# Bookkeeping of the adaLN column sums done on the Vector engine, and the loading of Q and K tiles for attention

A Trainium2 kernel in Tile, reviewed for correctness before it was run.

## The reference

~~~python
import math
import jax, jax.numpy as jnp
from jax import lax
import numpy as np
D_MODEL = 1024
BATCH = 1
SEQ = 1024
DEPTH = 2
GRID_W = 64
CTX_LEN = 256
MIX_WIDTH = D_MODEL
F_GROUPS = 4
F_CH = MIX_WIDTH // 2 // F_GROUPS
F_WIDTH = F_GROUPS * F_CH
H_DIFF = 4
DH = MIX_WIDTH // 2 // H_DIFF // 2
DV = 2 * DH
QK_WIDTH = H_DIFF * 2 * DH
ATT_WIDTH = H_DIFF * DV
F0 = 0
Q0 = F0 + F_WIDTH
K0 = Q0 + QK_WIDTH
V0 = K0 + QK_WIDTH
G0 = V0 + ATT_WIDTH
EVEN_IN = G0 + MIX_WIDTH
CONV_WIDTH = MIX_WIDTH
CONV_K = 3
ODD_IN = 4 * CONV_WIDTH
N_EVEN = (DEPTH + 1) // 2
N_ODD = DEPTH // 2
ROPE_BASE = 10000.0
Q_BLOCK = 128
EPS = 1e-6
ATTN_SCALE = DH ** -0.5
kernel_name = "hybrid_fourier_diffattn_shortconv_dit"
def rms_norm(x, g):
    x32 = x.astype(jnp.float32)
    y = x32 * lax.rsqrt(jnp.mean(x32 * x32, axis=-1, keepdims=True) + EPS)
    return (y * g.astype(jnp.float32)).astype(x.dtype)
def ada_params(cvec, w, b):
    m = jax.nn.silu(cvec) @ w + b
    return jnp.split(m, 3, axis=-1)
def modulate(x, g, shift, scale):
    return rms_norm(x, g) * (1.0 + scale) + shift
def need_ctx_after(i):
    return any(j % 2 == 0 for j in range(i + 1, DEPTH))
def lambda_init_fn(layer_idx):
    return 0.8 - 0.6 * math.exp(-0.3 * layer_idx)
def axial_rope_tables(rows):
    pos_r = jnp.repeat(jnp.arange(rows, dtype=jnp.float32), GRID_W)
    pos_c = jnp.tile(jnp.arange(GRID_W, dtype=jnp.float32), rows)
    half = DH // 2
    freqs = ROPE_BASE ** (-jnp.arange(0, half, 2, dtype=jnp.float32) / half)
    ang_r = pos_r[:, None] * freqs
    ang_c = pos_c[:, None] * freqs
    return (jnp.cos(ang_r), jnp.sin(ang_r), jnp.cos(ang_c), jnp.sin(ang_c))
def _rotate(x, cos, sin):
    x1, x2 = jnp.split(x, 2, axis=-1)
    return jnp.concatenate([x1 * cos - x2 * sin, x1 * sin + x2 * cos], axis=-1)
def apply_axial_rope(x, tabs):
    cos_r, sin_r, cos_c, sin_c = [t[None, :, None, None, :].astype(x.dtype) for t in tabs]
    xr, xc = jnp.split(x, 2, axis=-1)
    return jnp.concatenate([_rotate(xr, cos_r, sin_r), _rotate(xc, cos_c, sin_c)], axis=-1)
def fourier_mix(u):
    b, n, _ = u.shape
    u32 = u.reshape(b, n, F_GROUPS, F_CH).astype(jnp.float32)
    f = jnp.fft.fftn(u32, axes=(1, 3), norm="ortho").real
    return f.reshape(b, n, F_WIDTH).astype(u.dtype)
def split_kv(kv, k_g):
    b, n, _ = kv.shape
    k = rms_norm(kv[..., :QK_WIDTH].reshape(b, n, H_DIFF, 2, DH), k_g)
    v = kv[..., QK_WIDTH:].reshape(b, n, H_DIFF, DV)
    return k, v
def split_qkv(proj, q_g, k_g):
    b, n, _ = proj.shape
    q = rms_norm(proj[..., Q0:K0].reshape(b, n, H_DIFF, 2, DH), q_g)
    k, v = split_kv(proj[..., K0:G0], k_g)
    return q, k, v
def diff_attention(q, k, v, lam):
    b, n = q.shape[:2]
    nblk = n // Q_BLOCK
    qb = q.reshape(b, nblk, Q_BLOCK, H_DIFF, 2, DH).swapaxes(0, 1)
    def one_block(qblk):
        s = jnp.einsum('bqhmd,bkhmd->bhmqk', qblk, k,
                       preferred_element_type=jnp.float32) * ATTN_SCALE
        p = jax.nn.softmax(s, axis=-1)
        a = p[:, :, 0] - lam * p[:, :, 1]
        return jnp.einsum('bhqk,bkhv->bqhv', a.astype(v.dtype), v)
    o = lax.map(one_block, qb)
    return o.swapaxes(0, 1).reshape(b, n, H_DIFF, DV)
def even_output(proj, attn_o, subln_g, lam_init, w_out):
    b, n, _ = proj.shape
    fo = fourier_mix(proj[..., F0:Q0])
    ao = (rms_norm(attn_o, subln_g) * (1.0 - lam_init)).reshape(b, n, ATT_WIDTH)
    y = jnp.concatenate([fo, ao], axis=-1) * jax.nn.silu(proj[..., G0:])
    return y @ w_out
def short_conv_mixer(proj, conv_w, w_out):
    bg, cg, xt, g = jnp.split(proj, 4, axis=-1)
    u = cg * xt
    n = u.shape[1]
    pad = CONV_K // 2
    up = jnp.pad(u, ((0, 0), (pad, pad), (0, 0)))
    conv = sum(conv_w[t] * up[:, t:t + n] for t in range(CONV_K))
    return (bg * conv * jax.nn.silu(g)) @ w_out
def setup_inputs(seed: int = 0) -> dict:
    key = jax.random.key(seed)
    ks = jax.random.split(key, 20)
    f32 = jnp.float32
    D = D_MODEL
    nrm = lambda k, shape, s: (jax.random.normal(k, shape, f32) * s)
    return {
        "x": nrm(ks[0], (BATCH, SEQ, D), 1.0),
        "c": nrm(ks[1], (BATCH, D), 1.0),
        "ctx": nrm(ks[2], (BATCH, CTX_LEN, D), 1.0),
        "c_ctx": nrm(ks[3], (D,), 1.0),
        "norm_g": 1.0 + nrm(ks[4], (DEPTH, D), 0.02),
        "ada_w": nrm(ks[5], (DEPTH, D, 3 * D), D ** -0.5),
        "ada_b": nrm(ks[6], (DEPTH, 3 * D), 0.01),
        "even_w_in": nrm(ks[7], (N_EVEN, D, EVEN_IN), D ** -0.5),
        "even_q_norm": 1.0 + nrm(ks[8], (N_EVEN, DH), 0.02),
        "even_k_norm": 1.0 + nrm(ks[9], (N_EVEN, DH), 0.02),
        "even_lambda_q1": nrm(ks[10], (N_EVEN, DH), 0.1),
        "even_lambda_k1": nrm(ks[11], (N_EVEN, DH), 0.1),
        "even_lambda_q2": nrm(ks[12], (N_EVEN, DH), 0.1),
        "even_lambda_k2": nrm(ks[13], (N_EVEN, DH), 0.1),
        "even_subln": 1.0 + nrm(ks[14], (N_EVEN, DV), 0.02),
        "even_w_out": nrm(ks[15], (N_EVEN, MIX_WIDTH, D), MIX_WIDTH ** -0.5),
        "odd_w_in": nrm(ks[16], (N_ODD, D, ODD_IN), D ** -0.5),
        "odd_conv_w": nrm(ks[17], (N_ODD, CONV_K, CONV_WIDTH), CONV_K ** -0.5),
        "odd_w_out": nrm(ks[18], (N_ODD, CONV_WIDTH, D), CONV_WIDTH ** -0.5),
    }
def reference(x, c, ctx, c_ctx, norm_g, ada_w, ada_b, even_w_in, even_q_norm, even_k_norm,
              even_lambda_q1, even_lambda_k1, even_lambda_q2, even_lambda_k2, even_subln,
              even_w_out, odd_w_in, odd_conv_w, odd_w_out):
    n = x.shape[1]
    ROWS = n // GRID_W
    tabs = axial_rope_tables(ROWS)
    x_lat = x
    x_ctx = ctx
    for i in range(DEPTH):
        ctx_out = need_ctx_after(i)
        shift, scale, gate = ada_params(c, ada_w[i], ada_b[i])
        shift_c, scale_c, gate_c = ada_params(c_ctx, ada_w[i], ada_b[i])
        h = modulate(x_lat, norm_g[i], shift[:, None, :], scale[:, None, :])
        if i % 2 == 0:
            e = i // 2
            w_in = even_w_in[e]
            lam_init = lambda_init_fn(i)
            lam = (jnp.exp(jnp.sum(even_lambda_q1[e].astype(jnp.float32) * even_lambda_k1[e].astype(jnp.float32)))
                   - jnp.exp(jnp.sum(even_lambda_q2[e].astype(jnp.float32) * even_lambda_k2[e].astype(jnp.float32)))
                   + lam_init)
            hc = modulate(x_ctx, norm_g[i], shift_c, scale_c)
            if ctx_out:
                proj_c = hc @ w_in
                qc, kc, vc = split_qkv(proj_c, even_q_norm[e], even_k_norm[e])
                oc = diff_attention(qc, kc, vc, lam)
                yc = even_output(proj_c, oc, even_subln[e], lam_init, even_w_out[e])
            else:
                kc, vc = split_kv(hc @ w_in[:, K0:G0], even_k_norm[e])
            proj = h @ w_in
            q, k, v = split_qkv(proj, even_q_norm[e], even_k_norm[e])
            q = apply_axial_rope(q, tabs)
            k = apply_axial_rope(k, tabs)
            k_all = jnp.concatenate([kc, k], axis=1)
            v_all = jnp.concatenate([vc, v], axis=1)
            o = diff_attention(q, k_all, v_all, lam)
            y = even_output(proj, o, even_subln[e], lam_init, even_w_out[e])
        else:
            o_i = i // 2
            y = short_conv_mixer(h @ odd_w_in[o_i], odd_conv_w[o_i], odd_w_out[o_i])
            if ctx_out:
                hc = modulate(x_ctx, norm_g[i], shift_c, scale_c)
                yc = short_conv_mixer(hc @ odd_w_in[o_i], odd_conv_w[o_i], odd_w_out[o_i])
        x_lat = x_lat + gate[:, None, :] * y
        if ctx_out:
            x_ctx = x_ctx + gate_c * yc
    return x_lat
_drawn_inputs = setup_inputs
def setup_inputs(seed=0):
    import zlib
    import numpy as np
    out = dict(_drawn_inputs(seed))
    spreads = {}
    factors = {'even_q_norm': 8.0,
     'even_k_norm': 8.0,
     'even_lambda_q1': 8.0,
     'even_lambda_q2': 3.592,
     'even_subln': 7.583}
    for name, (base, spread) in spreads.items():
        noise = np.random.default_rng([zlib.crc32(name.encode()), seed]).standard_normal(out[name].shape)
        drawn = base * np.exp(spread * noise) if base else spread * noise
        out[name] = __import__('jax').numpy.asarray(drawn.astype(out[name].dtype))
    for name, factor in factors.items():
        out[name] = (out[name] * factor).astype(out[name].dtype)
    return out
~~~

## The kernel before

This version gave wrong values:

~~~text
output 0 (1, 1024, 1024): relative error 2.445e-01 (under 2e-2 is asked for); farthest at (0, 549, 634): 2.352529525756836 for -9.434578895568848
~~~

Parts that the change does not touch are left out, as marked.

~~~python
from contextlib import ExitStack
import numpy as np
import concourse.bass as bass
import concourse.tile as tile
from concourse import mybir
F32 = mybir.dt.float32
F32R = mybir.dt.float32r
AF = mybir.ActivationFunctionType
ALU = mybir.AluOpType
AX = mybir.AxisListType
PSUM = bass.MemoryType.PSUM
ENG = mybir.EngineType
MANUAL = {ENG.PE, ENG.DVE, ENG.Activation, ENG.Pool}
P = 128
D = 1024
DV = 128
T = 1024
TC = 256
KT = 8
NTC = TC // P
NK = NTC + T // P
NKEY = NK * P
NH = 4
EPS = 1e-6
LAM0 = 0.2
NB = 512
POOLK = 256
S_C, S_G, S_B, S_CW, S_SUB, S_QG, S_KG, S_L = 0, 16, 32, 80, 104, 105, 169, 233
S_N = 489
def block_kernel(tc, A):
# ... lines 31 to 33 left out
    def opn(name, side="left", space=None):
# ... lines 35 to 37 left out
        cm = tc.tile_pool(**kw)
# ... lines 39 to 51 left out
    small = const.tile([P, S_N], F32, name="small")
    nc.sync.dma_start(out=small, in_=A["small"])
    cst = const.tile([P, 2 + P], F32, name="cst")
    nc.sync.dma_start(out=cst, in_=A["cst"])
    sel, ident = cst[:, 0:2], cst[:, 2:2 + P]
    ones = const.tile([P, P], F32, name="ones")
    nc.vector.memset(ones, 1.0)
    mhalf = const.tile([P, 8], F32, name="mhalf")
    nc.vector.memset(mhalf, -0.5)
    ones_dv = const.tile([P, 1], F32, name="ones_dv")
    nc.vector.memset(ones_dv, 1.0 / P)
    xs = [[None] * KT for _ in range(2)]
    def load_x(half):
        for k in range(KT):
            t = hp.tile([P, NB], F32, name="xt", tag="h", bufs=33)
            nc.sync.dma_start(out=t, in_=A["xT"][k, :, half * NB:(half + 1) * NB])
            xs[half][k] = t
    cs = const.tile([P, KT, 32], F32, name="cs")
# ... lines 70 to 72 left out
    shiftc = [const.tile([P, KT, 2], F32, name=f"shift{L}") for L in range(2)]
    sc = [const.tile([P, KT, 2], F32, name=f"sc{L}") for L in range(2)]
    gate = [const.tile([P, KT], F32, name=f"gate{L}") for L in range(2)]
    bias1 = const.tile([P, 2, KT], F32, name="bias1")
# ... lines 77 to 79 left out
    def ada_load(L, j):
        ts = []
        for q in range(2):
            t = adap.tile([P, 4, NB], F32, name="ada_raw", bufs=3)
            nc.sync.dma_start(out=t, in_=A["ada"][L, j, q])
            ts.append(t)
        return ts
    def ada_half(ps, ts, kk):
        for i in range(4):
            nc.tensor.matmul(ps[32 * i:32 * i + 32, :], lhsT=cs[:, i + 4 * kk, :], rhs=ts[kk][:, i, :],
                             start=kk == 0, stop=kk == 1)
    def ada_mul(L, j, ts=None):
        ts = ts or ada_load(L, j)
        ps = pst.tile([P, NB], F32, name="ps_ada", tag="t", bufs=2)
# ... lines 94 to 96 left out
    def ada_ev(ps):
        ev = post.tile([P, NB], F32, name="ada_ev", tag="o", bufs=4)
        nc.scalar.copy(out=ev, in_=ps)
        return ev
    def ada_col(L, j, ev):
        ps2 = pst.tile([P, 8], F32, name="ps_col", tag="t", bufs=2)
# ... lines 103 to 105 left out
    def ada_use(L, j, p3):
        n = p3.shape[2]
        bb = S_B + 24 * L
        if j < 4:
            ks = slice(2 * j, 2 * j + 2)
            nc.vector.tensor_tensor(
                out=shiftc[L][:, ks, :n], in0=p3[:, 0:2, :],
                in1=small[:, bb + 2 * j:bb + 2 * j + 2].unsqueeze(2).broadcast_to([P, 2, n]), op=ALU.add)
            nc.vector.tensor_tensor(
                out=sc[L][:, ks, :n], in0=p3[:, 2:4, :],
                in1=bias1[:, L, ks].unsqueeze(2).broadcast_to([P, 2, n]), op=ALU.add)
            nc.vector.tensor_tensor(
                out=sc[L][:, ks, :n], in0=sc[L][:, ks, :n],
                in1=small[:, S_G + 8 * L + 2 * j:S_G + 8 * L + 2 * j + 2].unsqueeze(2).broadcast_to([P, 2, n]),
                op=ALU.mult)
        else:
            ks = slice(4 * (j - 4), 4 * (j - 4) + 4)
            nc.vector.tensor_tensor(
# ... lines 124 to 127 left out
    def wraw():
        if wsrc:
            raw = wp.tile([P, P * KT], F32, name="wraw", bufs=2)
            nc.sync.dma_start(out=raw, in_=wsrc.pop(0))
            wq.append(raw)
    def whalf(raw, w, c, eng):
        nc.scalar.copy(out=w[0][:, c], in_=raw[:, c])
        eng.tensor_tensor(out=w[1][:, c], in0=raw[:, c], in1=f32(w[0][:, c]), op=ALU.subtract)
    def wtiles():
        pool, nhi = wpools[0]
        wpools.append(wpools.pop(0))
        W.append(tuple(pool.tile([P, P * KT], F32R, name=q, bufs=nhi) for q in ("whi", "wlo")))
        return W[-1]
    def wnext(n=1, eng=nc.gpsimd):
        for _ in range(n):
            if not wq:
                return
            whalf(wq.pop(0), wtiles(), slice(0, P * KT), eng)
            wraw()
    def squares_sum(tiles, n, pool):
        a = [pool.tile([P, NB], F32, name="ssq", tag="th", bufs=2) for _ in range(2)]
        def step(k):
# ... lines 150 to 152 left out
            else:
                sq = pool.tile([P, NB], F32, name="sq", tag="o", bufs=4)
# ... lines 155 to 159 left out
    def token_sums(a, n):
        ps = pst.tile([P, 8], F32, name="ps_ss", tag="t", bufs=2)
# ... lines 162 to 164 left out
    def rms_diag(ps, n, pool, tag):
        nt = n // P
        rs = const.tile([P, 4], F32, name="rs", bufs=2)
# ... lines 168 to 170 left out
        dg = pool.tile([P, NB], F32, name="dg", tag=tag[0], bufs=tag[1])
        nc.vector.tensor_tensor(out=dg[:, :n].rearrange("p (t q) -> p t q", t=nt),
                                in0=ident.unsqueeze(1).broadcast_to([P, nt, P]),
                                in1=rs[:, :nt].unsqueeze(2).broadcast_to([P, nt, P]), op=ALU.mult)
        return dg
    def rms_rows(dg, n, pool, tag):
        psr = pst.tile([P, NB], F32, name="ps_r", tag="t", bufs=2)
        nc.tensor.matmul(psr[:, :n], lhsT=ones, rhs=dg[:, :n], start=True, stop=True)
        r = pool.tile([P, NB], F32, name="r", tag=tag[0], bufs=tag[1])
        nc.scalar.copy(out=r[:, :n], in_=psr[:, :n])
        return r
    def modulated(xs, n, L, ks, col, pool, tag, bufs, eng):
        hs = []
        for k in ks:
# ... lines 185 to 187 left out
            hi = pool.tile([P, n], F32R, name="hhi", tag=tag, bufs=bufs)
            nc.scalar.copy(out=hi, in_=x)
            hs.append((hi, pool.tile([P, n], F32R, name="hlo", tag=tag, bufs=bufs)))
# ... lines 191 to 194 left out
    l2 = const.tile([P, 2], F32, name="l2")
    neglam = const.tile([P, 1], F32, name="neglam")
    g08 = const.tile([P, 1], F32, name="g08")
    def lam():
        lw = post.tile([P, 2, 64], F32, name="lw", tag="sqk", bufs=1)
# ... lines 200 to 207 left out
    gains = post.tile([P, 2, 64], F32, name="gains")
    nc.vector.tensor_scalar(out=gains[:, 0, :], in0=small[:, S_QG:S_QG + 64], scalar1=0.125, scalar2=None,
                            op0=ALU.mult)
    nc.vector.tensor_copy(out=gains[:, 1, :], in_=small[:, S_KG:S_KG + 64])
    kd = tc.dram_tile((2, NH, P, NK, P), F32, name="kd")
    qd = tc.dram_tile((2, NH, P, KT, P), F32, name="qd")
    vd = tc.dram_tile((NH, P, NK, P), F32, name="vd")
    def proj_step(ps, tt, c, k):
        if tt < NTC:
            hh, hl = (a[:, tt * P:(tt + 1) * P] for a in HC[k])
        else:
            half, o = divmod(tt - NTC, 4)
            hh, hl = (a[:, o * P:(o + 1) * P] for a in H[half][k])
# ... lines 221 to 223 left out
        nc.tensor.matmul(ps, lhsT=hh, rhs=wlo, start=False, stop=k == KT - 1)
    jobs = []
    def tick():
        if jobs:
            jobs.pop(0)()
    def proj_tok(tt, c, at=()):
        ps = acc.tile([P, NB], F32, name="ps_tok", tag="acc", bufs=6)
# ... lines 231 to 235 left out
    def qk_norm(ps):
        sq = post.tile([P, NB], F32, name="sqk", bufs=1)
        nc.scalar.activation(out=sq, in_=ps, func=AF.Square)
        s8 = post.tile([P, 8], F32, name="s8", bufs=2)
# ... lines 240 to 243 left out
    def qk_scaled(ps, s8):
        kn = post.tile([P, NB], F32, name="kn", bufs=2)
        nc.vector.tensor_tensor(out=kn.rearrange("p (a d) -> p a d", d=64), in0=ps.rearrange("p (a d) -> p a d", d=64),
                                in1=s8.unsqueeze(2).broadcast_to([P, 8, 64]), op=ALU.mult)
        return kn
    def qk_a(ps, w, tt, kn=None):
        kn = kn or qk_scaled(ps, qk_norm(ps))
        k3 = kn.rearrange("p (a d) -> p a d", d=64)
        ctx_ = w == 1 and tt < NTC
        if not ctx_:
            t = tt - NTC
            t1, t2 = gt[w]
            o = post.tile([P, NB], F32, name="ko", tag="o", bufs=4)
# ... lines 257 to 259 left out
            for s in range(2):
                nc.vector.tensor_tensor(out=o5[:, :, :, s, :], in0=k5[:, :, :, 1 - s, :],
                                        in1=g2[:, :, s, :].unsqueeze(1).broadcast_to([P, 8, 2, 16]), op=ALU.mult)
            nc.vector.tensor_tensor(out=k3, in0=k3, in1=t1[:, t:t + 1, :].broadcast_to([P, 8, 64]), op=ALU.mult)
        od = post.tile([P, NB], F32, name="od", bufs=3)
        if ctx_:
            nc.vector.tensor_tensor(out=od.rearrange("p (a d) -> p a d", d=64), in0=k3, op=ALU.mult,
                                    in1=gains[:, 1:2, :].broadcast_to([P, 8, 64]))
        else:
            nc.vector.tensor_add(out=od, in0=o, in1=kn)
        return od, w, tt
    def qk_b(*a):
        jobs.append(lambda: qk_t(*a))
    def qk_t(od, w, tt):
        pt = pst.tile([P, NB], F32, name="ps_t", tag="t", bufs=2)
        for a in range(NH):
            nc.tensor.transpose(pt[:, a * P:(a + 1) * P], od[:, a * P:(a + 1) * P], ident)
        th = post.tile([P, NB], F32R, name="th", tag="th", bufs=2)
        nc.scalar.copy(out=th, in_=pt)
        tl = post.tile([P, NB], F32R, name="tl", tag="tl", bufs=2)
        nc.vector.tensor_sub(out=tl, in0=pt, in1=f32(th))
        for i, t in enumerate((th, tl)):
            dst = (qd, kd)[w][i, :, :, tt - NTC * (1 - w), :]
            nc.sync.dma_start(out=dst.rearrange("a p d -> p a d"), in_=f32(t).rearrange("p (a d) -> p a d", a=NH))
    man = tc.manual_schedule(engines=MANUAL)
# ... lines 285 to 287 left out
    HC = [None] * KT
    H = [[None] * KT for _ in range(2)]
    rope = wp.tile([P, 2, KT, 64], F32, name="rope", tag="whi", bufs=6)
# ... lines 291 to 294 left out
    for k in range(KT):
        t = hcp.tile([P, TC], F32, name="xc", tag="hc", bufs=17)
        nc.sync.dma_start(out=t, in_=A["ctxT"][k])
        xc.append(t)
    first = [2, 3, 4, 5, 0, 1]
    accs = [acc.tile([P, NB], F32, name="ps_tok", tag="acc", bufs=6) for _ in first]
    fins = []
    gt = {}
    V, G = nc.vector, nc.gpsimd
# ... lines 304 to 307 left out
    def m_hi(x, h, n, col, pool, tag, *ks):
        for k in ks:
            h[k] = [pool.tile([P, n], F32R, name=q, tag=tag[0], bufs=tag[1]) for q in ("hhi", "hlo")]
# ... lines 311 to 315 left out
    def x_scale(half, *ks):
        m_scale(xs[half], rows[half], 0, *ks)
    def x_hi(half, *ks):
        m_hi(xs[half], H[half], NB, 0, hp, ("h", 33), *ks)
# ... lines 320 to 326 left out
    def ctx_next(j):
        ks = (2 * j, 2 * j + 1)
        m_scale(xc, rows[2], 1, *ks)
        m_hi(xc, HC, TC, 1, hcp, ("hc", 17), *ks)
        m_lo(xc, HC, 1, *ks)
# ... lines 332 to 337 left out
    def ada_ps():
        return pst.tile([P, NB], F32, name="ps_ada", tag="t", bufs=2)
    def rope_gains(w):
        t1 = post.tile([P, KT, 64], F32, name=f"gt1_{w}")
        G.tensor_tensor(out=t1, in0=rope[:, 0], in1=gains[:, w:w + 1, :].broadcast_to([P, KT, 64]), op=ALU.mult)
        t2 = post.tile([P, KT, 64], F32, name=f"gt2_{w}")
        o4 = t2.rearrange("p t (c s j) -> p t c s j", c=2, s=2)
        i4 = rope[:, 1].rearrange("p t (c s j) -> p t c s j", c=2, s=2)
        g4 = gains[:, w, :].rearrange("p (c s j) -> p c s j", c=2, s=2)
        for s in range(2):
            for c in range(2):
                G.tensor_tensor(out=o4[:, :, c, s, :], in0=i4[:, :, c, s, :],
                                in1=g4[:, c, 1 - s, :].unsqueeze(1).broadcast_to([P, KT, 16]), op=ALU.mult)
        gt[w] = (t1, t2)
    HA, HB = slice(0, NB), slice(NB, 2 * NB)
# ... lines 353 to 358 left out
    d0 = diag(ps, NB)
    raw, w = wq.pop(0), wtiles()
    whalf(raw, w, HA, G)
    ada_half(psa, araw, 1)
    ev = ada_ev(psa)
    rows = [rms_rows(d0, NB, post, ("tl", 2)), None, None]
    ada_col(0, 0, ev)
    sqc, ac = squares_sum(xc, TC, post)
    x_next(0)
    whalf(raw, w, HB, G)
    for j in (1, 2):
        araw = [ada_load(0, j)] if j == 1 else araw + [ada_load(0, j)]
        wraw()
    for k in range(KT):
        sqc(k)
    def ada_next():
        psa = ada_ps()
        a = araw.pop(0)
        ada_half(psa, a, 0)
        ada_half(psa, a, 1)
        return ada_ev(psa)
    def w_split():
        raw, w = wq.pop(0), wtiles()
        whalf(raw, w, HA, G)
        whalf(raw, w, HB, G)
# ... lines 384 to 388 left out
    w_split()
    araw.append(ada_load(0, 3))
    wraw()
    rows[2] = rms_rows(dc, TC, post, ("tl", 2))[:, :TC]
    ctx_next(0)
    steps(0, 3)
# ... lines 395 to 421 left out
    steps(2, 3)
    rows[1] = rms_rows(d1, NB, post, ("tl", 2))
    rope_gains(1)
    x_scale(1, 0, 1, 2, 3)
# ... lines 426 to 434 left out
    x_lo(1, 2, 3)
    s8 = qk_norm(accs[1])
    x_scale(1, 6, 7)
    x_hi(1, 6, 7)
    x_lo(1, 4, 5)
    x_lo(1, 6, 7)
    kn.append(qk_scaled(accs[1], s8))
    steps(3, 2, 3, 4, 5)
    wnext()
    rope_gains(0)
    wnext()
    man.__exit__(None, None, None)
    man = tc.manual_schedule(engines={ENG.PE})
    man.__enter__()
    adas = [(0, 4), (0, 5)] + [(1, j) for j in range(6)]
    evs = []
    alds = []
    def ada_m(half):
        if half == 0 and adas:
            evs.append((*adas.pop(0), post.tile([P, NB], F32, name="ada_sum", tag="o", bufs=4), alds.pop()))
            if adas:
                alds.append(ada_load(*adas[0]))
        if not evs:
            return
        s, ts = evs[-1][2:]
        for i in range(4):
            k = i + 4 * half
            if k:
                V.scalar_tensor_tensor(out=s, in0=ts[half][:, i, :], scalar=cs[:, k, 0:1], in1=s, op0=ALU.mult,
                                       op1=ALU.add)
            else:
                V.tensor_scalar(out=s, in0=ts[0][:, 0, :], scalar1=cs[:, 0, 0:1], scalar2=None, op0=ALU.mult)
    def ada_c(L, j, s, _):
        ps2 = pst.tile([P, 4], F32, name="ps_col", tag="t", bufs=2)
        for b in range(4):
            nc.tensor.matmul(ps2[:, b:b + 1], lhsT=s[:, b * P:(b + 1) * P], rhs=ones[:, 0:1], start=True, stop=True)
        ada_use(L, j, ps2.unsqueeze(2))
    def ada_step(n):
        if n % 2 and len(evs) > (1 if adas else 0):
            jobs.append(lambda a=evs.pop(0): ada_c(*a))
    for i, tt in enumerate(first):
        qk_b(*qk_a(accs[i], 1, tt, kn.pop(0) if kn else None))
    for tt in range(len(first), NK):
        qk_b(*qk_a(proj_tok(tt, 0, (6,) if tt > len(first) else ()), 1, tt))
    wnext(2)
    for tt in range(NK):
        if tt == 1:
            wnext(2)
        ada_step(tt)
        if tt == 0:
            alds.append(ada_load(*adas[0]))
        ps = proj_tok(tt, 1, (3, 6))
        ada_m(tt % 2)
        v = post.tile([P, NB], F32, name="vo", tag="o", bufs=4)
        nc.scalar.copy(out=v, in_=ps)
# ... lines 490 to 493 left out
    for tt in range(NTC, NK):
        if tt == NTC + 1:
            wnext(2)
        if len(fins) > 1:
            qk_b(*fins.pop(0))
        ada_step(tt)
        fins.append(qk_a(proj_tok(tt, 2, (5, 7)), 0, tt))
        ada_m(tt % 2)
    wnext(3)
    sgd = tc.dram_tile((KT, P, T), F32, name="sgd")
    def proj_feat(w, rhs, half, at=()):
        ps = acc.tile([P, NB], F32, name="ps_feat", tag="acc", bufs=6)
# ... lines 506 to 509 left out
            a, b = whi[:, k * P:(k + 1) * P], wlo[:, k * P:(k + 1) * P]
            nc.tensor.matmul(ps, lhsT=a, rhs=rhs[half][k][0], start=k == 0, stop=False)
            nc.tensor.matmul(ps, lhsT=a, rhs=rhs[half][k][1], start=False, stop=False)
            nc.tensor.matmul(ps, lhsT=b, rhs=rhs[half][k][0], start=False, stop=k == KT - 1)
        return ps
    def gate_tile(f, pool, bufs=2, at=()):
        w = W[12 + f]
        for half in range(2):
            ps = proj_feat(w, H, half, at)
            s = pool.tile([P, NB], F32, name="sg_o", tag="o", bufs=bufs)
            nc.scalar.activation(out=s, in_=ps, func=AF.Silu)
            nc.sync.dma_start(out=sgd[f, :, half * NB:(half + 1) * NB], in_=s)
    for i in range(2):
        qk_b(*fins.pop(0))
    gate_tile(0, post, 4, (7,))
    assert not (adas or evs or jobs)
    cls("post", "hc", "ada")
    fod = tc.dram_tile((4, P, T), F32, name="fod")
    ftab = opn("ftab", "right")
    tabs = ftab.tile([P, 4, 4, NB], F32R, name="tabs")
    for i in range(4):
        nc.gpsimd.dma_start(out=tabs[:, i], in_=A["dft"][i])
    ftx = ftab.tile([P, NB + 2], F32R, name="ftx")
    nc.gpsimd.dma_start(out=ftx, in_=A["dftx"])
    zodd, alt = ftx[:, 0:NB], ftx[:, NB:NB + 2]
    cht = ftab.tile([P, 4, P], F32R, name="cht")
    nc.gpsimd.dma_start(out=cht, in_=A["dftc"])
    ge = opn("ge", "right")
    for f in range(1, KT):
        wnext()
        gate_tile(f, ge)
    wnext(4)
    EO = [ftab.tile([P, 4, NB], F32R, name=f"eo{i}") for i in range(4)]
    for n in range(4):
        psa = proj_tok(NTC + n, 3)
        a = ge.tile([P, NB], F32, name="fa", bufs=2)
        nc.scalar.copy(out=a, in_=psa)
        psb = proj_tok(NTC + n + 4, 3)
        for i, op in enumerate((ALU.add, ALU.subtract)):
            e = ge.tile([P, NB], F32, name=f"fe{i}", bufs=1)
# ... lines 550 to 557 left out
    def w0next(n=1, eng=nc.gpsimd):
        for _ in range(n):
            if wq:
                raw = wq.pop(0)
                w = []
                for i in range(2):
                    src = raw[:, i * NB:(i + 1) * NB]
                    o = wp.tile([P, 2, NB], F32R, name="wop", bufs=4)
                    nc.scalar.copy(out=o[:, 0, :], in_=src)
                    eng.tensor_tensor(out=o[:, 1, :], in0=src, in1=f32(o[:, 0, :]), op=ALU.subtract)
                    w.append(o)
                W.append(w)
                wraw()
    wraw()
# ... lines 572 to 574 left out
    def split(pool, src, n, name, bufs=1):
        hi = pool.tile([P, n], F32R, name=name + "h", bufs=bufs)
        nc.scalar.copy(out=hi, in_=src)
        lo = pool.tile([P, n], F32R, name=name + "l", bufs=bufs)
        nc.vector.tensor_sub(out=lo, in0=src, in1=f32(hi))
        return hi, lo
    def fft_a(g):
        cs_ = slice(g * P, (g + 1) * P)
        pc = acc.tile([P, NB], F32, name="ps_gc", tag="acc", bufs=6)
        ps = acc.tile([P, NB], F32, name="ps_gs", tag="acc", bufs=6)
        p5 = pst.tile([P, 8], F32, name="ps_g5", tag="t", bufs=2)
        for i, (pp, th, tl) in enumerate(((pc, 0, 1), (ps, 2, 3))):
            for n in range(4):
                xh, xl = EO[2 * i][:, n, cs_], EO[2 * i + 1][:, n, cs_]
                nc.tensor.matmul(pp, lhsT=xh, rhs=tabs[:, th, n], start=n == 0, stop=False)
                nc.tensor.matmul(pp, lhsT=xh, rhs=tabs[:, tl, n], start=False, stop=False)
                nc.tensor.matmul(pp, lhsT=xl, rhs=tabs[:, th, n], start=False, stop=i == 1 and n == 3)
                if i == 0:
                    nc.tensor.matmul(p5[:, 0:2], lhsT=xh, rhs=alt, start=n == 0, stop=False)
# ... lines 594 to 601 left out
    def fft_b(g, sg, ch, cl, sh, sl, dh, dl):
        p6 = pst.tile([P, 8], F32, name="ps_f5", tag="t", bufs=2)
        mid = fev.tile([P, 2], F32, name="mid", bufs=2)
        pe, po = (pst.tile([P, NB], F32, name=n, tag="t", bufs=2) if g == 3 else
                  acc.tile([P, NB], F32, name=n, tag="acc", bufs=6) for n in ("ps_fe", "ps_fo"))
# ... lines 607 to 612 left out
        e = fev.tile([P, NB], F32, name="fee", bufs=1)
        nc.scalar.copy(out=e, in_=pe)
        fo = fev.tile([P, T], F32, name="fo", bufs=3)
# ... lines 616 to 618 left out
        for h in range(2):
            (nc.gpsimd if g == 3 else nc.vector).tensor_tensor(
                out=fo[:, h * NB:(h + 1) * NB], in0=fo[:, h * NB:(h + 1) * NB], in1=sg[h], op=ALU.mult)
        nc.gpsimd.dma_start(out=fod[g], in_=fo)
    sgs = []
    for g, slot in enumerate(((ge, "o", 2), (ge, "fa", 2), (ge, ("fe0", "fe1"), 1), (ge, "o", 2))):
        sgs.append([])
        for h in range(2):
            tag = slot[1] if g != 2 else slot[1][h]
            t = slot[0].tile([P, NB], F32, name="sgf", tag=tag, bufs=slot[2])
            nc.sync.dma_start(out=t, in_=sgd[g, :, h * NB:(h + 1) * NB])
            sgs[g].append(t)
    prev = fft_a(0)
    for g in range(1, 4):
# ... lines 633 to 643 left out
    pp = opn("pp", "right")
    av = opn("av", "right")
    Yh, Yl = [[None] * KT for _ in range(2)], [[None] * KT for _ in range(2)]
    CH = ((0, 512), (512, 512), (1024, 256))
    S = [sco.tile([P, 3 * NB], F32, name=f"S{m}") for m in range(2)]
    NG = 2 * NH
    NQ = 4 * NG
    preps, tiles, z0s, groups = {}, {}, {}, {}
    def att_prep(h, q):
        v = ap_.tile([P, NKEY], F32, name="v", bufs=2)
        ks, qs, loads = [], [], []
        for m in range(2):
            rows = slice(64 * m, 64 * m + 64)
            qq = ap_.tile([P, T], F32R, name="qq", bufs=4)
            kk = [ap_.tile([P, NKEY], F32R, name=n, bufs=4) for n in ("kh", "kl")]
            for t, srcs in ((qq, (qd[0], qd[1])), (kk[0], (kd[0], kd[0])), (kk[1], (kd[1], kd[1]))):
                for i, src in enumerate(srcs):
                    loads.append(lambda t=t[64 * i:64 * i + 64, :], src=src[h, rows]: q.dma_start(
                        out=f32(t), in_=src.rearrange("p t d -> p (t d)")))
            ks.append(kk)
            qs.append(qq)
        loads.append(lambda: q.dma_start(out=v, in_=vd[h].rearrange("p t d -> p (t d)")))
        preps[h] = (ks, qs, v)
        return loads
    def score(i, m):
        ks, qs, _ = preps[i // 8]
        q = qs[m][:, (i % 8) * P:(i % 8 + 1) * P]
        for c0, cn in CH:
            kc = slice(c0, c0 + cn)
            nc.tensor.matmul(S[m][:, kc], lhsT=q, rhs=ks[m][0][:, kc], start=True, stop=False)
            nc.tensor.matmul(S[m][:, kc], lhsT=q, rhs=ks[m][1][:, kc], start=False, stop=True)
    def rowmax(i, m):
        nm = av.tile([P, 1], F32, name=f"nm{m}", bufs=2)
        nc.vector.tensor_reduce(out=nm, in_=S[m][:, :NKEY], op=ALU.max, axis=AX.X, negate=True)
        tiles[i, m, "nm"] = nm
    def expo(i, m):
        p = (pp, av)[m].tile([P, NKEY], F32, name=f"p{m}", bufs=(4, 2)[m])
        if m == 0:
            if i % 4 == 0:
                z0s[i // 4] = av.tile([P, 4], F32, name="z0", bufs=3)
            z = z0s[i // 4][:, i % 4:i % 4 + 1]
        else:
            z = av.tile([P, 1], F32, name="z1", bufs=2)
        nc.scalar.activation(out=p, in_=S[m][:, :NKEY], func=AF.Exp, bias=tiles.pop((i, m, "nm")), accum_out=z)
        tiles[i, m] = (p, z)
    def combine(i):
        p0, z0 = tiles[i, 0]
        p1, z1 = tiles.pop((i, 1))
        c = av.tile([P, 1], F32, name="cc", bufs=2)
        nc.vector.reciprocal(out=c, in_=z1)
        nc.vector.scalar_tensor_tensor(out=c, in0=c, scalar=neglam, in1=z0, op0=ALU.mult, op1=ALU.mult)
        ks = slice(NKEY - POOLK, NKEY)
        if POOLK:
            nc.gpsimd.tensor_tensor(out=p1[:, ks], in0=p1[:, ks], in1=c.broadcast_to([P, POOLK]), op=ALU.mult)
            nc.gpsimd.tensor_tensor(out=p0[:, ks], in0=p0[:, ks], in1=p1[:, ks], op=ALU.add)
        ks = slice(0, NKEY - POOLK)
        nc.vector.scalar_tensor_tensor(out=p0[:, ks], in0=p1[:, ks], scalar=c, in1=p0[:, ks], op0=ALU.mult,
                                       op1=ALU.add)
    def turn(i, c):
        n = min(4, NK - 4 * c)
        pt = pst.tile([P, NB], F32, name="ps_t", tag="t", bufs=2)
        p0 = tiles[i, 0][0]
# ... lines 706 to 708 left out
        at = av.tile([P, NB], F32, name="aT", bufs=4)
        nc.scalar.copy(out=at[:, :n * P], in_=pt[:, :n * P])
        groups[i, c] = at
    def values(i):
        g, j = divmod(i, 4)
        v = preps[i // 8][2]
        ps = pst.tile([P, NB], F32, name="ps_av", tag="t", bufs=2)[:, :P]
# ... lines 716 to 718 left out
        if j == 0:
            o = av.tile([P, 4, P], F32, name="o", bufs=2)
            ss = av.tile([P, 4], F32, name="ss", bufs=2)
            sg = av.tile([P, NB], F32, name="sga", bufs=2)
# ... lines 723 to 726 left out
    def squares(i):
        g, j = divmod(i, 4)
        o, ss, _ = groups[g, "f"]
        sq = av.tile([P, P], F32, name="osq", bufs=1)
        nc.scalar.activation(out=sq, in_=o[:, j, :], func=AF.Square, accum_out=ss[:, j:j + 1])
    def fin_a(g, eng=nc.gpsimd):
        o, ss, _ = groups[g, "f"]
        z0 = z0s.pop(g)
        nc.gpsimd.tensor_tensor(out=z0, in0=z0, in1=z0, op=ALU.mult)
        nc.gpsimd.tensor_scalar(out=z0, in0=z0, scalar1=EPS, scalar2=None, op0=ALU.mult)
        nc.gpsimd.tensor_scalar(out=ss, in0=ss, scalar1=1.0 / DV, scalar2=None, op0=ALU.mult)
        nc.gpsimd.tensor_tensor(out=ss, in0=ss, in1=z0, op=ALU.add)
        nc.gpsimd.tensor_tensor(out=ss, in0=ss, in1=mhalf[:, 0:4], op=ALU.pow)
        eng.tensor_tensor(out=o, in0=o, in1=ss.unsqueeze(2).broadcast_to([P, 4, P]), op=ALU.mult)
    def fin_b(g):
        f, half = NH + g // 2, g % 2
        o, _, sg = groups.pop((g, "f"))
        pt = pst.tile([P, NB], F32, name="ps_o", tag="t", bufs=2)
        for j in range(4):
            nc.tensor.transpose(pt[:, j * P:(j + 1) * P], o[:, j, :], ident)
        y = av.tile([P, NB], F32, name="y", bufs=1)
        nc.vector.scalar_tensor_tensor(out=y, in0=pt, scalar=g08, in1=sg, op0=ALU.mult, op1=ALU.mult)
        yh = yao.tile([P, NB], F32R, name="yh", tag="y", bufs=16)
        nc.scalar.copy(out=yh, in_=y)
        yl = yao.tile([P, NB], F32R, name="yl", tag="y", bufs=16)
# ... lines 752 to 756 left out
    def proj_feat2(w, half, at={}):
        ps = acc.tile([P, NB], F32, name="ps_feat", tag="acc", bufs=6)
# ... lines 759 to 766 left out
    def fo_load(half, pool, tag, bufs, ypool, ytag):
        src, ys = {}, {}
        for g2 in (0, 2):
            st = pool.tile([P, T], F32, name="src", tag=tag, bufs=bufs)
            yt = [ypool.tile([P, T], F32R, name="yfo", tag=ytag, bufs=4) for _ in range(2)]
# ... lines 772 to 776 left out
    def fo_split(half, src, ys, g, eng):
        yh, yl = ys[g]
        if eng is nc.gpsimd:
            eng.tensor_copy(out=yh, in_=src[g])
        else:
            nc.scalar.copy(out=yh, in_=src[g])
        eng.tensor_tensor(out=yl, in0=src[g], in1=f32(yh), op=ALU.subtract)
        Yh[half][g], Yl[half][g] = yh, yl
    for ld in att_prep(0, nc.sync):
        ld()
    w0next(2)
    for i in range(NQ):
        if i % 8 == 0 and i // 8 + 1 < NH:
            loads = att_prep(i // 8 + 1, nc.scalar)
        if i % 8 > 1:
            for _ in range(min(3 if i % 8 == 2 else 2, len(loads))):
                loads.pop(0)()
        score(i, 0)
        if i >= 2:
            turn(i - 2, 0)
            turn(i - 2, 1)
        rowmax(i, 0)
        if i:
            combine(i - 1)
        if i >= 3:
            squares(i - 3)
        if i >= 6 and i % 4 == 2:
            fin_a((i - 6) // 4)
        expo(i, 0)
        score(i, 1)
        if i >= 2:
# ... lines 808 to 810 left out
        if i >= 2:
            values(i - 2)
        if i >= 7 and i % 4 == 3:
            fin_b((i - 7) // 4)
        if i == 4:
# ... lines 816 to 824 left out
    Y = [[None] * KT for _ in range(2)]
    y0(0)
    pend = [proj_feat2(W[0], 0, {1: lambda: turn(NQ - 2, 2), 2: lambda: values(NQ - 2), 4: lambda: turn(NQ - 1, 0),
                                 5: lambda: (turn(NQ - 1, 1), squares(NQ - 2)), 7: lambda: turn(NQ - 1, 2)})]
    values(NQ - 1)
    squares(NQ - 1)
    fin_a(NG - 1, nc.vector)
    pend.append(proj_feat2(W[1], 0))
    w0next(eng=nc.vector)
    fin_b(NG - 1)
# ... lines 835 to 838 left out
    hsl = [slice(0, NB), slice(NB, T)]
    halves = lambda t: [t[:, h] for h in hsl]
    def out0(half, f, ps):
        hs = hsl[half]
        xr = mp.tile([P, NB], F32, name="xr", bufs=2)
        nc.sync.dma_start(out=xr, in_=A["xT"][f, :, hs])
        if half == 0:
            x1.append(halves(xp.tile([P, T], F32, name="x1", tag="x1", bufs=KT)))
# ... lines 847 to 852 left out
        else:
            s = mp.tile([P, NB], F32, name="x1sq", bufs=1)
# ... lines 855 to 858 left out
    def part(src, pool, tag, bufs, eng):
        o = pool.tile([P, 2, NB], F32R, name=tag, bufs=bufs)
# ... lines 861 to 863 left out
    def mod1(half, ks, r):
        for k in ks:
            t = x1[k][half]
            nc.vector.tensor_mul(out=t, in0=t, in1=r)
            nc.scalar.activation(out=t, in_=t, func=AF.Identity, scale=sc[1][:, k, 0:1], bias=shiftc[1][:, k, 0:1])
    pend.append(proj_feat2(W[2], 0))
    cls("at", "av")
    mp = opn("m")
# ... lines 872 to 874 left out
    ssq = [mp.tile([P, NB], F32, name="x1ss", bufs=2) for half in range(2)]
# ... lines 876 to 878 left out
    BSRC = {1: 0, 2: 2, 3: 3, 4: 2, 5: 0, 6: 0, 7: 1}
    def bop(p, x, k, eng=None, tt=True):
        q = [*x[k], *x[k + 4 if p not in (1, 5) else k]]
        if tt:
            i = {5: (0, 1, 0), 7: (1, 1, 3), 6: (0, 3, 0), 4: (2, 2, 0)}.get(p)
            if i:
                nc.vector.tensor_tensor(out=q[i[0]], in0=q[i[1]], in1=q[i[2]], op=ALU.subtract)
        B[p][k] = part(q[BSRC[p]], hA if p < 3 else hB, f"B{p}", 4, eng or nc.vector)
    B = {i: [None] * 4 for i in range(1, 8)}
    w2 = opn("w2")
    wpools[:] = [wp, wp, wp, wp, w2, w2]
    raws, wops, done = {}, {}, set()
    NGR = 20
    def wload(g):
        if g < NGR:
            raws[g] = []
            for i in range(2):
                pool = (wp, w2)[g % 2]
                t = pool.tile([P, KT * P], F32, name="wraw", bufs=2)
                if g < 16:
                    nc.sync.dma_start(out=t, in_=A["wodd"][g // 2, ((1, 2), (3, 0))[g % 2][i]])
                else:
                    nc.sync.dma_start(out=t, in_=A["wo1"][2 * (g - 16) + i])
                raws[g].append(t)
    def wop(g, p, eng=None):
        lo, hi = slice(0, NB), slice(NB, T)
        a, b = raws[g]
        tt = lambda out, x, y, op: nc.gpsimd.tensor_tensor(out=out, in0=x, in1=y, op=op)
        if p == 1:
            src = a[:, lo]
        elif p == 2:
            src = a[:, hi]
        elif p == 5:
            src = w2.tile([P, NB], F32, name="s1", bufs=1)
# ... lines 913 to 921 left out
        elif p == 4:
            src = b[:, hi]
        else:
            src = a[:, hi]
        pool = wpools[0]
        wpools.append(wpools.pop(0))
        wops[g, p] = part(src, pool, "wop", 4 if pool is wp else 2,
                         eng or (nc.gpsimd if p in (4, 7) else nc.vector))
        if p == 2 and (g, 5) in done:
            tt(a[:, hi], a[:, hi], a[:, lo], ALU.subtract)
        done.add((g, p))
# ... lines 933 to 935 left out
    def product(g, p, mid=None, later=False):
        bank = "ZXZYXYXX"[p]
        start = p in (1, 5, 2)
        more = not start
        if start:
            banks[g, bank] = acc.tile([P, NB], F32, name="ps" + bank, bufs={"X": 3, "Y": 2, "Z": 1}[bank])
        ps, w = banks[g, bank], wops.pop((g, p))
        for k in range(4):
            if mid and k == mid[0]:
                mid[1]()
            a, b = (w[:, i, k * P:(k + 1) * P] for i in range(2))
            x = B[p][k]
            nc.tensor.matmul(ps, lhsT=a, rhs=x[:, 0, :], start=start and k == 0, stop=False, skip_group_check=more)
            nc.tensor.matmul(ps, lhsT=a, rhs=x[:, 1, :], start=False, stop=False, skip_group_check=more)
            nc.tensor.matmul(ps, lhsT=b, rhs=x[:, 0, :], start=False, stop=k == 3,
                             skip_group_check=more)
        fin = finish1 if g < 16 else finish2
        if later:
            return lambda: fin(g, p)
        fin(g, p)
    part22 = {}
    us, ysd = {}, []
    def finish1(g, p):
        ct, gated = divmod(g, 2)
        X, Y_, Z = (banks.get((g, i)) for i in "XYZ")
        if p == 1:
            if g == 1:
                us[g] = [mp.tile([P, NB], F32, name="y", tag="x1ss", bufs=2) for _ in range(2)]
            else:
                us[g] = halves(xp.tile([P, T], F32, name="y", tag="x1", bufs=KT) if gated else
                               cp.tile([P, T], F32, name="u", bufs=1))
# ... lines 967 to 975 left out
        elif p == 7:
            c = part22[g] = mp.tile([P, NB], F32, name="c22", tag="xr", bufs=2)
# ... lines 978 to 981 left out
        elif p == 3:
            nc.vector.tensor_tensor(out=h1, in0=h1, in1=Y_, op=ALU.add)
            if gated:
                nc.scalar.activation(out=h1, in_=h1, func=AF.Silu)
            nc.vector.tensor_tensor(out=h1, in0=h1, in1=part22.pop(g), op=ALU.mult)
            if gated:
                conv(ct, us[g - 1], us[g])
    def conv(ct, u, y):
# ... lines 990 to 992 left out
        for half in range(2):
            v = mp.tile([P, NB], F32, name="v", tag=("r", "x1sq")[half], bufs=1)
# ... lines 995 to 998 left out
            nc.vector.tensor_mul(out=y[half], in0=y[half], in1=v)
        ysd.append(y)
    xres = {}
    def finish2(g, p):
        f = 2 * (g - 16)
        X, Y_, Z = (banks.get((g, i)) for i in "XYZ")
        def take(ps, i, q):
            if q not in xres:
                pool, tag, bufs = slots[q[0] - f][q[1]]
                xr = xres[q] = pool.tile([P, NB], F32, name="out", tag=tag, bufs=bufs)
# ... lines 1009 to 1034 left out
    order += [(19, 4), (19, 3)]
    assert sorted(order) == [(g, p) for g in range(NGR) for p in range(1, 8)]
    for half in range(2):
        y0(half)
        for f in range(KT):
            if half == 0 or f < KT - 1:
                w0next()
            if half == 1 and f == KT - 2:
                wload(0)
                wload(1)
            if pend:
                ps = pend.pop(0)
            else:
                ps = proj_feat2(W[half * KT + f], half)
            if half == 1 and f == KT - 1:
                for q in order[:5]:
                    wop(*q)
# ... lines 1052 to 1054 left out
            out0(half, f, ps)
            if half == 1 and f == 0:
                dg = stats1(0)
            if half == 1 and f == 1:
                r = rms_rows(dg, NB, mp, ("r", 1))
                mod1(0, range(KT), r)
# ... lines 1061 to 1069 left out
    LEAD = 5
# ... lines 1071 to 1076 left out
    V, G = nc.vector, nc.gpsimd
    scm = lambda k: sc[1][:, k, 0:1]
    shm = lambda k: shiftc[1][:, k, 0:1]
    def scaled(k):
        t = x1[k][1]
# ... lines 1082 to 1084 left out
    def hi(p, k):
        o = B[p][k] = hB.tile([P, 2, NB], F32R, name=f"B{p}", bufs=4)
# ... lines 1087 to 1139 left out
    wn = 13
    for n, (g, p) in enumerate(order):
        if n < 12:
            continue
        while wn < min(n + LEAD + 1, len(order)):
            wop(*order[wn])
            wn += 1
# ... lines 1147 to 1158 left out
_PERM = np.concatenate([np.arange(512), [512], np.arange(1023, 512, -1)])
# ... lines 1160 to 1167 left out
def _constants():
# ... lines 1169 to 1182 left out
    C, S = np.cos(ang), np.sin(ang)
# ... lines 1184 to 1225 left out
def kernel(**inputs):
# ... lines 1227 to 1230 left out
    for name, a in _layout(inputs).items():
        arrays[f"in_{name}_dram"] = a
        A[name] = nc.dram_tensor(f"in_{name}_dram", a.shape, mybir.dt.from_np(a.dtype), kind="ExternalInput").ap()
    A["out"] = nc.dram_tensor("out_0_dram", (KT, P, T), F32, kind="ExternalOutput").ap()
# ... lines 1235 to 1242 left out
~~~

## The change

The adaLN products of the later column blocks are summed on VectorE in two halves, spread over successive projection trips. A finished sum now moves from `evs` to a separate list `sums`, so only complete sums are turned into columns, and no trip touches a sum after its second half. For attention, each K tile (high or low part) is now filled on both partition halves by one DMA whose DRAM source is broadcast twice, instead of two DMAs. That makes nine loads per head, issued at most two per query block.

~~~diff
--- before.py
+++ after.py
@@ -446,9 +446,9 @@
     man.__exit__(None, None, None)
     man = tc.manual_schedule(engines={ENG.PE})
     man.__enter__()
     adas = [(0, 4), (0, 5)] + [(1, j) for j in range(6)]
-    evs = []
+    evs, sums = [], []
     alds = []
     def ada_m(half):
         if half == 0 and adas:
             evs.append((*adas.pop(0), post.tile([P, NB], F32, name="ada_sum", tag="o", bufs=4), alds.pop()))
@@ -463,16 +463,18 @@
                 V.scalar_tensor_tensor(out=s, in0=ts[half][:, i, :], scalar=cs[:, k, 0:1], in1=s, op0=ALU.mult,
                                        op1=ALU.add)
             else:
                 V.tensor_scalar(out=s, in0=ts[0][:, 0, :], scalar1=cs[:, 0, 0:1], scalar2=None, op0=ALU.mult)
-    def ada_c(L, j, s, _):
+        if half:
+            sums.append(evs.pop()[:3])
+    def ada_c(L, j, s):
         ps2 = pst.tile([P, 4], F32, name="ps_col", tag="t", bufs=2)
         for b in range(4):
             nc.tensor.matmul(ps2[:, b:b + 1], lhsT=s[:, b * P:(b + 1) * P], rhs=ones[:, 0:1], start=True, stop=True)
         ada_use(L, j, ps2.unsqueeze(2))
     def ada_step(n):
-        if n % 2 and len(evs) > (1 if adas else 0):
-            jobs.append(lambda a=evs.pop(0): ada_c(*a))
+        if n % 2 and sums:
+            jobs.append(lambda a=sums.pop(): ada_c(*a))
     for i, tt in enumerate(first):
         qk_b(*qk_a(accs[i], 1, tt, kn.pop(0) if kn else None))
     for tt in range(len(first), NK):
         qk_b(*qk_a(proj_tok(tt, 0, (6,) if tt > len(first) else ()), 1, tt))
@@ -521,9 +523,9 @@
             nc.sync.dma_start(out=sgd[f, :, half * NB:(half + 1) * NB], in_=s)
     for i in range(2):
         qk_b(*fins.pop(0))
     gate_tile(0, post, 4, (7,))
-    assert not (adas or evs or jobs)
+    assert not (adas or evs or sums or jobs)
     cls("post", "hc", "ada")
     fod = tc.dram_tile((4, P, T), F32, name="fod")
     ftab = opn("ftab", "right")
     tabs = ftab.tile([P, 4, 4, NB], F32R, name="tabs")
@@ -655,12 +657,14 @@
         for m in range(2):
             rows = slice(64 * m, 64 * m + 64)
             qq = ap_.tile([P, T], F32R, name="qq", bufs=4)
             kk = [ap_.tile([P, NKEY], F32R, name=n, bufs=4) for n in ("kh", "kl")]
-            for t, srcs in ((qq, (qd[0], qd[1])), (kk[0], (kd[0], kd[0])), (kk[1], (kd[1], kd[1]))):
-                for i, src in enumerate(srcs):
-                    loads.append(lambda t=t[64 * i:64 * i + 64, :], src=src[h, rows]: q.dma_start(
-                        out=f32(t), in_=src.rearrange("p t d -> p (t d)")))
+            for i in range(2):
+                loads.append(lambda t=qq[64 * i:64 * i + 64, :], src=qd[i, h, rows]: q.dma_start(
+                    out=f32(t), in_=src.rearrange("p t d -> p (t d)")))
+            for i in range(2):
+                loads.append(lambda t=kk[i], src=kd[i, h, rows]: q.dma_start(
+                    out=f32(t), in_=src.rearrange("p t d -> p (t d)").unsqueeze(0).broadcast_to([2, 64, NKEY])))
             ks.append(kk)
             qs.append(qq)
         loads.append(lambda: q.dma_start(out=v, in_=vd[h].rearrange("p t d -> p (t d)")))
         preps[h] = (ks, qs, v)
@@ -788,9 +792,9 @@
     for i in range(NQ):
         if i % 8 == 0 and i // 8 + 1 < NH:
             loads = att_prep(i // 8 + 1, nc.scalar)
         if i % 8 > 1:
-            for _ in range(min(3 if i % 8 == 2 else 2, len(loads))):
+            for _ in range(min(2, len(loads))):
                 loads.pop(0)()
         score(i, 0)
         if i >= 2:
             turn(i - 2, 0)
~~~

## The check

The check is the build for the chip, then a run in the instruction-level simulator with its race detector on. The run must end, and the outputs must be finite and agree with the reference within bounds. The ways it can end:

A. it passes
B. a data race: two accesses to the same memory (SBUF, PSUM or DRAM) that nothing orders, a PSUM bank conflict among them
C. a semaphore race: a wait that different increments can meet, or an increment or clear that is not ordered with a wait and can change what the wait sees
D. deadlock or hang: instructions wait on each other for ever, whether the build finds the cycle, the simulator stops, or the run times out
E. NaN or inf turns up in an output or on the way
F. wrong values: finite, but they differ from the reference by more than the check allows
G. a read of memory that was never written or still holds another tile's data, or an access out of bounds
H. the build refuses the kernel: no space, an operand or instruction that the hardware rules do not allow, or a check of the builder such as low-precision accumulation
I. the chip stops the program with an error

## The review, before the run

**The earlier wrong values.** In the old code the last block, `(1, 5)`, enters `evs` at tt=6 of the Q loop and gets its second half at tt=7. At tt=8 `adas` is empty but `evs` is not, so `ada_m(0)` runs the first half again. Its `V.tensor_scalar(out=s, ...)` restarts the sum. At tt=9 `ada_step` pops the block and `ada_m(1)` returns at once, so the column holds only k=0..3. Block j=5 writes `ks = slice(4, 8)` of the layer-1 gate, which is channels 512 to 1023. The reported worst element is in channel 634, so the place fits.

**New lists, trip by trip.**
- V loop, tt=0: `(0,4)` enters `evs` and gets its first half.
- tt=1: `ada_step` finds `sums` empty. `ada_m(1)` finishes the block and moves it.
- tt=3, 5, 7, 9: `ada_step` pops `(0,4)`, `(0,5)`, `(1,0)`, `(1,1)`, each before that trip's `ada_m(1)` adds the next. `sums` never holds more than one entry, so `pop()` and `pop(0)` agree.
- Q loop from tt=2: `(1,3)`, `(1,4)`, `(1,5)` start at 2, 4, 6. Pops at 3, 5, 7, 9 give `(1,2)` through `(1,5)`.
- tt=8 and tt=9: `if not evs: return` stops `ada_m`.

Eight jobs are queued at the same trips as before. The tick count and `assert not (adas or evs or sums or jobs)` are therefore unaffected. `evs.pop()[:3]` matches `ada_c(L, j, s)`, and the default argument binds the tuple when the lambda is made.

**Slots.** `ada_sum` (tag "o", bufs 4) and `ada_raw` (bufs 3) are allocated and first written in the old order. Four VectorE instructions disappear and none is added, so no new wait cycle arises here.

**Load counts.** Per m there are two Q and two K loads, so 2·4+1 = 9 with V. The loop issues two at each of i%8 = 2..5 and one at 6. All are issued before the next head's first `score`. For the last head the list is already empty and `min(2, len(loads))` is 0.

**Reuse in flight.** `kh`, `kl` and `qq` have four slots, two per head. Loads for head h+1 overwrite head h−1, whose last `score` was at i%8=7, before the first new load. `v` has two slots. Its old tile is last read by `values(i - 2)` at i%8=1, and the new one is loaded at 6. Tile orders the rest, including the reads of `kd` after the stores in `qk_t`.

**The broadcast DMA: least trusted.** The destination `f32(t)` is [128, 1280]. The source is `unsqueeze(0).broadcast_to([2, 64, NKEY])`. Both name 163,840 elements. In flat order source (c, r) goes to partition 64c+r, which is the duplication `score` needs: Q high on partitions 0–63, Q low on 64–127, the same K on both.

The ranks differ, though, and every other visible DMA whose two shapes can be read matches them exactly. A strict shape check in the builder would refuse it. If the builder split the SBUF side into [2, 64, 1280], a later dim would step partitions, which the Trainium skill's "DMA: Bandwidth & Descriptors" page says mis-addresses. As written, the SBUF side keeps its partitions in dim 0 and the extra dim is on the DRAM side. That page allows a repeated source and picks the engine count from the two sides' own outer dims; here 2 and 128 give at most two engines, which is slow but right. Each element of the destination is written once.

**Dtypes and numerics.** Both sides are float32 views, so there is no cast on the ACT or SP queue. K values and score arithmetic are unchanged. The adaLN sum covers k=0..7 once, and the `ones` matmul folds the partitions.

**Chances.** A 0.64, B 0.03, C 0.01, D 0.03, E 0.01, F 0.08, G 0.03, H 0.16, I 0.01.

Forecast: A

## The result

The version passed the check.

## Why

**The adaLN sums.** The run before failed with relative error 2.445e-01, farthest at channel 634. The old lists account for that. Block `(1, 5)` enters `evs` at tt=6 of the Q loop and is finished at tt=7. At tt=8 `adas` is empty but `evs` is not, so `V.tensor_scalar(out=s, in0=ts[0][:, 0, :], ...)` starts the finished sum again and adds only k=1, 2, 3. At tt=9 `ada_step` pops the block before `ada_m(1)` runs. The column then holds half of its eight terms. It feeds `ks = slice(4 * (j - 4), 4 * (j - 4) + 4)` of layer 1's gate, which is channels 512 to 1023, and 634 lies among them.

In the new code `if half: sums.append(evs.pop()[:3])` takes a block out of `evs` as soon as its second half is issued. At tt=8 and tt=9 of the Q loop `if not evs: return` ends `ada_m`. Pops occur at tt=3, 5, 7, 9 of both loops, eight for eight blocks. `sums` never holds more than one entry, and each entry carries its own L and j.

A small slip would break this. Without the `if half:` guard, the block would leave `evs` after its first half, and the second half would find nothing to add to. Every block would then be half a sum.

**Slots.** `ada_sum` shares tag "o" (bufs 4) with `vo` and `ko`. The order of allocation is unchanged, and four VectorE instructions are gone. The run before reached the comparison of values, so that order did not deadlock then.

**Loads and reuse.** Head 0's nine loads are all issued before the loop. For each later head nine loads are issued during the head before it: two at each of i%8 = 2 to 5 and one at 6. The old limit of three on the first trip served thirteen. `kh`, `kl` and `qq` have four slots, two per head. New loads overwrite the head before the current one, whose last `score` was at i%8=7, before any new load. Tile orders the write after that read.

**The broadcast K load.** Source `[2, 64, NKEY]` and destination `[128, NKEY]` both hold 163,840 elements. In flat order (c, r) goes to partition 64c+r, and each destination element is named once. `score` contracts all 128 partitions, with Q high above Q low. It therefore needs the same K on both halves, and this order gives it. The pass shows that the build accepts the differing ranks. Had the two copies been interleaved row by row, partitions 1–63 would have held the wrong K rows for Q high, and the scores would have been wrong at full size.

**What is not settled.** Both parts of the change came in one run, so no run shows that the sums alone cured the error. By reading, the old two-DMA loads put the same data in place, so they do not explain it. The pass is also a weak test of partitions 64–127. They were written and finite, but K there meets only the low part of Q, and how large an error in that term the bound would let through is not run. For those rows the flat-order argument carries the weight.

## On a chip

How the chip's descriptor generator walks a three-dimensional DRAM source against a 128-partition SBUF destination is not run. By the Trainium skill's page "DMA: Bandwidth & Descriptors", outer sizes of 2 and 128, if the instruction carries them so, confine each K load to two engines, so the cost in time is open. Nothing shown settles either point on silicon.

## The review in hindsight

The forecast was right. The deciding step was the count through the two loops: "at tt=8 `adas` is empty but `evs` is not, so `ada_m(0)` runs the first half again". It tied this to channels 512 to 1023, where the reported element lies. The same count on the new lists gave eight finished blocks and eight pops.

The doubt about the broadcast DMA was put in the right place, with 0.16 on a refusal by the builder. The lines shown could not close it, because no other visible DMA whose two shapes can be read has sides of different rank. The run closed it as far as the build goes.

One thing was not weighed. The review checked that the flat order gives both halves the same K, but did not say how weakly the outputs would test partitions 64–127, which meet only the low part of Q.

## What to carry to other kernels

When a list holds both unfinished and finished work, walk the last trips, after the source of new work has run dry. A step that asks only whether the list is empty may run again on an entry that is already complete. Moving an entry to a separate list at the moment it is finished removes that case, provided the step works on the list of unfinished entries alone. When one DMA replaces several, compare element counts and flat order on both sides, see whether each destination element is still named once, and check that on the SBUF side no dimension after the first steps partitions.
